# A change to a kernel

A Trainium2 kernel in Tile. Each change is traced through the code before it is run; then its result is given, and at the end why.

## The inputs

From the reference program:

~~~python
D_MODEL = 1024
BATCH = 1
SEQ = 512
DEPTH = 2
DEC_BATCH = 8
DEC_SEQ = 1
PAST_LEN = 1024
PAGE_SIZE = 128
N_AB = (DEPTH + 1) // 2
N_C = DEPTH // 2
D_INNER = 2 * D_MODEL
SSM_HEAD_DIM = 64
SSM_HEADS = D_INNER // SSM_HEAD_DIM
SSM_GROUPS = 4
SSM_STATE = 128
SSM_CONV = 4
SSM_CHUNK = 128
CONV_DIM = D_INNER + 2 * SSM_GROUPS * SSM_STATE
NSA_HEADS = 16
NSA_KV = 2
NSA_HPG = NSA_HEADS // NSA_KV
NSA_HEAD_DIM = 64
CMP_LEN = 32
CMP_STRIDE = 16
CMP_HIDDEN = 128
SLC_LEN = 64
SLC_TOPN = 16
WINDOW = 512
Q_BLOCK = 128
ROPE_THETA = 10000.0
FORCE_SCORE = 1e4
D_CONF = D_MODEL
CONF_CONV = 31
D_FF = 2816
FFN_CONV = 3
EPS = 1e-6
PROJ_SPLITS = (D_INNER, CONV_DIM, SSM_HEADS, NSA_HEADS * NSA_HEAD_DIM,
               2 * NSA_KV * NSA_HEAD_DIM, 2 * NSA_KV * NSA_HEAD_DIM, 2 * NSA_KV * NSA_HEAD_DIM,
               3 * NSA_HEADS)
D_PROJ = sum(PROJ_SPLITS)
D_MIX0 = D_INNER + NSA_HEADS * NSA_HEAD_DIM
kernel_name = 'hybrid_ssd_nsa_conformer_convffn_step'
~~~

The reference program's inputs, by name, type and shape:

~~~text
x_prompt: float32 [1, 512, 1024]
x_sample: float32 [8, 1, 1024]
state_ssm: float32 [1, 8, 32, 64, 128]
state_ssm_conv: float32 [1, 8, 3, 3072]
cache_cmp: float32 [1, 80, 128, 2, 2, 64]
cache_slc: float32 [1, 80, 128, 2, 2, 64]
cache_win: float32 [1, 8, 512, 2, 2, 64]
state_conf_conv: float32 [1, 8, 30, 1024]
state_ffn_conv: float32 [2, 8, 2, 5632]
page_table: int32 [8, 8]
norm_g: float32 [2, 4, 1024]
ab_w_in: float32 [1, 1024, 6992]
ab_conv_w: float32 [1, 4, 3072]
ab_conv_b: float32 [1, 3072]
ab_dt_bias: float32 [1, 32]
ab_a_log: float32 [1, 32]
ab_d_skip: float32 [1, 32]
ab_ssm_norm: float32 [1, 2048]
ab_cmp_pe: float32 [1, 2, 32, 64]
ab_cmp_w1: float32 [1, 2, 2048, 128]
ab_cmp_b1: float32 [1, 2, 128]
ab_cmp_w2: float32 [1, 2, 128, 64]
ab_cmp_b2: float32 [1, 2, 64]
ab_w_out: float32 [1, 3072, 1024]
c_w_pw1: float32 [1, 1024, 2048]
c_b_pw1: float32 [1, 2048]
c_dw_w: float32 [1, 31, 1024]
c_dw_b: float32 [1, 1024]
c_ln_g: float32 [1, 1024]
c_ln_b: float32 [1, 1024]
c_w_pw2: float32 [1, 1024, 1024]
c_b_pw2: float32 [1, 1024]
ffn_w_up: float32 [2, 1024, 5632]
ffn_conv_w: float32 [2, 3, 5632]
ffn_conv_b: float32 [2, 5632]
ffn_w_down: float32 [2, 2816, 1024]
~~~

## The kernel

This version passes the check below. Parts that the changes do not touch are left out, as marked.

~~~python
import math
from contextlib import ExitStack
import numpy as np
import concourse.bass as bass
import concourse.bacc as bacc
import concourse.tile as tile
from concourse import mybir
from concourse._compat import with_exitstack
F32 = mybir.dt.float32
F32R = mybir.dt.float32r
I32 = mybir.dt.int32
AF = mybir.ActivationFunctionType
# ... lines 13 to 15 left out
DRAM = bass.MemoryType.DRAM
D = 1024
KD = 8
S = 512
NB = 8
T = S + NB
PAST = 1024
HALF = ((0, 256), (256, 520))
HEADS = 32
EPS = 1e-6
DFF = 2816
NPAIR = 22
NPHYS = 80
DOWN_GROUPS = ((0, 4), (4, 8), (8, 11), (11, 14), (14, 18), (18, 22))
# ... lines 30 to 35 stand in the diff
def _vec_layout():
    off = 0
    for name, n in (("ng", 64), ("sw", 96), ("sb", 24), ("sn", 16), ("dsk", 16), ("cb1", 2), ("cb2", 2),
                    ("dtb", 1), ("alog", 1), ("bp1", 16), ("dww", 248), ("dwb", 8), ("lng", 8),
                    ("lnb", 8), ("bp2", 8), ("fw", 264), ("fb", 88)):
# ... lines 41 to 53 left out
def _constants():
# ... lines 55 to 62 left out
    sw = np.zeros((128, 128))
# ... lines 64 to 89 left out
def _layout(i):
    A = np.ascontiguousarray
# ... lines 92 to 113 left out
    out["vec"] = A(np.concatenate([v[n] for n in VEC], 1))
    w = i["ab_w_in"][0]
    z0, x0, d0, q0, k0, g0 = 0, 2048, 5120, 5152, 6176, 6944
    zeros = np.zeros((D, 32), w.dtype)
    parts = [w[:, k0:k0 + 768], w[:, q0:q0 + 1024],
             w[:, d0:d0 + 32], zeros, w[:, g0:g0 + 48], zeros[:, :16]]
    for g in range(4):
        parts += [w[:, x0 + 512 * g:x0 + 512 * g + 512], w[:, x0 + 2048 + 128 * g:x0 + 2176 + 128 * g],
# ... lines 122 to 128 stand in the diff
    w = i["c_w_pw1"][0].reshape(KD, 128, 2, 8, 128)
    out["w_pw1"] = A(w.transpose(3, 1, 2, 0, 4)).reshape(8, 128, 2048)
    out["w_pw2"] = A(i["c_w_pw2"][0])
    out["h_sc"] = A(i["state_ssm_conv"][0].reshape(NB, 3, 24, 128).transpose(3, 2, 1, 0)).reshape(128, 24 * 24)
    out["h_cf"] = A(i["state_conf_conv"][0].reshape(NB, 30, 8, 128).transpose(3, 2, 1, 0)).reshape(128, 8 * 240)
    out["h_ff"] = A(i["state_ffn_conv"].reshape(2, NB, 2, 44, 128).transpose(0, 4, 3, 2, 1)).reshape(2, 128, 44 * 16)
    out["st"] = A(i["state_ssm"][0].reshape(NB, 4, 4, 128, 128).transpose(1, 3, 2, 0, 4)).reshape(4, 128, 4096)
    c = i["cache_cmp"][0].reshape(NPHYS, 8, 8, 2, 2, 2, 64)
    out["c_cmp"] = A(c.transpose(0, 3, 6, 4, 5, 2, 1)).reshape(NPHYS * 128, 256)
    c = i["cache_slc"][0].reshape(NPHYS, 128, 2, 128)
# ... lines 139 to 157 left out
def _unpack(o):
    A = np.ascontiguousarray
    y = o["o_y"].reshape(128, KD, T).transpose(2, 1, 0).reshape(T, D)
    yp, ys = A(y[:S])[None], A(y[S:])[:, None]
# ... lines 162 to 180 left out
def step_kernel(ctx: ExitStack, tc: tile.TileContext, I, O, stage=99, dbg=None):
    nc = tc.nc
    cp = ctx.enter_context(tc.tile_pool(name="cp", bufs=1))
    P = {"bk": ctx.enter_context(tc.tile_pool(name="bk", bufs=2)),
         "xp": ctx.enter_context(tc.tile_pool(name="xp", bufs=1))}
    P["raw"] = ctx.enter_context(tc.tile_pool(name="raw", bufs=3, side="right"))
    dp = ctx.enter_context(tc.tile_pool(name="dp", bufs=1, space=DRAM))
# ... lines 188 to 190 left out
    def V(name, j=0):
        o, n = VEC[name]
        return vec[:, o + j:o + j + 1]
# ... lines 194 to 196 left out
    ones = cp.tile([128, 128], F32, name="ones")
# ... lines 198 to 200 left out
    ident, tri = cst0[:, 0:128], cst0[:, 128:256]
    epsT = cp.tile([128, 1], F32, name="epsT")
    nc.vector.memset(epsT, EPS)
    def split(hi, lo, src):
        nc.scalar.activation(hi, src, AF.Copy)
        nc.vector.tensor_sub(lo, src, hi.bitcast(F32))
    def wload(src, n, name, tag):
        res = []
        for j in range(n):
            raw = P["raw"].tile([128, 1024], F32, tag="raw", name="raw_" + name)
            nc.sync.dma_start(raw, src[:, j * 1024:j * 1024 + 1024])
            pool = P["w" + tag]
            hi = pool.tile([128, 1024], F32R, tag="h", name="wh_" + name)
            lo = pool.tile([128, 1024], F32R, tag="l", name="wl_" + name)
            split(hi, lo, raw)
            res.append((hi, lo))
        return res
    def mm3(ps, w, wc, xh, xl, first, last):
        hi, lo = w
        nc.tensor.matmul(ps, hi[:, wc], xh, start=first, stop=False)
        nc.tensor.matmul(ps, hi[:, wc], xl, start=False, stop=False)
        nc.tensor.matmul(ps, lo[:, wc], xh, start=False, stop=last)
    def dense(ps, w, x, hf, c0, c1):
        xh, xl = x[hf]
        cs = slice(c0 - X0[hf], c1 - X0[hf])
        for k in range(KD):
            mm3(ps, w, slice(k * 128, k * 128 + 128), xh[:, k, cs], xl[:, k, cs], k == 0, k == KD - 1)
    def sumsq(wk, ps, src, ks):
# ... lines 229 to 248 stand in the diff
            nc.vector.scalar_tensor_tensor(xf[:, :c1 - c0], src(k), V("ng", (l * 4 + i) * 8 + k), r,
                                           op0=ALU.mult, op1=ALU.mult)
            split(xh[:, k], xl[:, k], xf[:, :c1 - c0])
    def hrows(hf):
        return lambda k: h[:, k, X0[hf]:HALF[hf][1]]
# ... lines 254 to 261 stand in the diff
                                           op0=ALU.mult, op1=ALU.mult)
            nc.vector.tensor_add(h[:, k, c0:c1], h[:, k, c0:c1], t[:, :c1 - c0])
    def acc_half(psp, ws, rhs, f, first, bias=None):
        for m in range(KD):
            ps = psp(f.shape[2])
            for j, (w, (xh, xl)) in enumerate(zip(ws, rhs)):
                mm3(ps, w, slice(m * 128, m * 128 + 128), xh, xl, j == 0, j == len(ws) - 1)
            if not first:
                nc.vector.tensor_add(f[:, m], ps, f[:, m])
            elif bias is None:
                nc.scalar.activation(f[:, m], ps, AF.Copy)
            else:
                nc.scalar.activation(f[:, m], ps, AF.Identity, bias=bias(m))
    def new_x(name, hf):
        n = HALF[hf][1] - X0[hf]
        return tuple(P["xp"].tile([128, KD, n], F32R, tag="x%d%s" % (hf, p), name="x%d%s%s" % (hf, p, name))
                     for p in "hl")
    def new_acc(hf):
        n = HALF[hf][1] - HALF[hf][0]
        return P["fa"].tile([128, KD, n], F32, tag="facc%d" % hf, name="facc%d" % hf)
    def dn(n):
        return P["fp"].tile([128, 512], F32, tag="dn", name="dn", bufs=3)[:, :n]
    def ns(n):
        return P["fp"].tile([128, 512], F32, tag="ns", name="ns", bufs=1)[:, :n]
    def ffn(l, x, after):
        fu = P["fp"]
        facc = {}
        with tc.tile_pool(name="fk%d" % l, bufs=2) as fk:
# ... lines 290 to 339 left out
            last = len(DOWN_GROUPS) - 1
            for gi, (m0, m1) in enumerate(DOWN_GROUPS):
# ... lines 342 to 351 left out
                wd = [wload(I["w_down"][l, m * 128:m * 128 + 128, :], 1, "dn", "d")[0] for m in range(m0, m1)]
                if gi == last:
                    wu = [up(m) for m in range(*skew)]
                for hf in range(2):
                    if gi == last:
                        for m in range(*skew):
                            g[m] = pair(m, (hf,), wu[m - skew[0]], g.get(m))
                    down(wd, [g[m] for m in range(m0, m1)], hf, gi == 0)
# ... lines 360 to 375 stand in the diff
        bk = P["bk"]
        with tc.tile_pool(name="ck", bufs=2) as ck:
            hp = ck.tile([128, 8, NB], F32, name="chp", bufs=1)
            dw = VV("dww").rearrange("p (j m) -> p j m", j=31)
            nc.gpsimd.dma_start(O["o_ch"], I["h_cf"])
            for n in range(2):
                hist = ck.tile([128, 4, 30, NB], F32, tag="chist", name="chist", bufs=1)
                nc.gpsimd.dma_start(hist.rearrange("p a b c -> p (a b c)"), I["h_cf"][:, n * 960:n * 960 + 960])
                nc.gpsimd.tensor_mul(hist, hist, dw[:, 0:30, 4 * n:4 * n + 4].rearrange("p j m -> p m j")[:, :, :, None]
                                     .to_broadcast([128, 4, 30, NB]))
# ... lines 386 to 391 left out
            cv = ck.tile([128, KD, T], F32, name="cv", bufs=1)
            glu = {}
            def gated(m, hfs, ws):
                if m not in glu:
                    glu[m] = ck.tile([128, 30 + T], F32, tag="glu", name="glu", bufs=NGLU)
                    nc.gpsimd.memset(glu[m][:, 0:30], 0.0)
                for s in range(2):
                    ps = fu.tile([128, 1024], F32, tag="up", name="pw1", bufs=2)
                    for hf in hfs:
                        c0, c1 = HALF[hf]
                        dense(ps[:, 256 + c0:256 + c1], ws[s], x, hf, c0, c1)
                    r0, r1 = HALF[hfs[0]][0], HALF[hfs[-1]][1]
                    u = ps[:, 256 + r0:256 + r1]
                    if s == 0:
                        pa = u
                    else:
                        g = glu[m][:, 30 + r0:30 + r1]
                        nc.scalar.activation(g, u, AF.Sigmoid, bias=V("bp1", 8 + m))
                        nc.vector.scalar_tensor_tensor(g, pa, V("bp1", m), g, op0=ALU.add, op1=ALU.mult)
            def conv(m):
# ... lines 412 to 418 left out
                for d in range(taps):
                    n = (30 - d) * 8 + m
                    dh = ck.tile([128, 128], F32R, tag="dh", name="dh", bufs=3)
# ... lines 422 to 450 left out
            for hf, (c0, c1) in enumerate(HALF):
                n = c1 - c0
                y[hf] = new_x("c", hf)
                ps = ns(n)
                for k in range(KD):
                    nc.tensor.matmul(ps, ones, cv[:, k, c0:c1], start=k == 0, stop=k == KD - 1)
                nmu = bk.tile([128, 266], F32, tag="lnv", name="nmu", bufs=1)[:, :n]
                nc.scalar.activation(nmu, ps, AF.Copy, scale=-1.0 / D)
# ... lines 459 to 466 stand in the diff
                    t2 = bk.tile([128, 266], F32, tag="sq", name="sl", bufs=2)[:, :n]
                    nc.scalar.activation(t2, t, AF.Silu, bias=V("lnb", k), scale=V("lng", k))
                    split(y[hf][0][:, k, 0:n], y[hf][1][:, k, 0:n], t2)
            ws = [wload(I["w_pw2"][k * 128:k * 128 + 128, :], 1, "pw2", "u" if k < 4 else "d")[0] for k in range(8)]
            for hf, (c0, c1) in enumerate(HALF):
                f = new_acc(hf)
# ... lines 473 to 479 stand in the diff
            return mp.tile([128, 512], F32, tag="acc", name="acc", bufs=2)[:, :n]
# ... lines 481 to 494 stand in the diff
        ax = ExitStack()
        ap = ax.enter_context(tc.tile_pool(name="ma", bufs=1))
        KH = [ap.tile([128, 1184], F32R, name="KH%d" % g) for g in range(2)]
        KL = [ap.tile([128, 1184], F32R, name="KL%d" % g) for g in range(2)]
        VB = ap.tile([128, 2, 4, 2, 128], F32R, name="VB")
        VC = ap.tile([32, 2, 128], F32R, name="VC")
        vcS = ap.tile([64, NB, 128], F32, name="vcS")
        vnew = ap.tile([64, 128], F32, name="vnew")
        PT = ap.tile([128, 13, 128], F32, name="PT")
        pnT = ap.tile([64, 128], F32, name="pnT")
        idx = ap.tile([128, 64], I32, name="idx")
        p1 = ExitStack()
        tp = p1.enter_context(tc.tile_pool(name="mt", bufs=2))
        x = []
        for hf in range(2):
# ... lines 510 to 535 left out
        for hf in range(2):
            prenorm(P["bk"], lambda n: gen(n, "ns"), hf, lambda k: x[hf][:, k, 0:HALF[hf][1] - X0[hf]], 0, 0, x_in)
        def gather(dst, src, n):
# ... lines 539 to 546 left out
        def dense_rope(mt, name, scale):
            raw = tp.tile([128, T], F32, tag="raw", name=name)
            dst = tp.tile([128, T], F32, tag="rot", name=name + "r")
            for ps, c0, c1 in dense2(mt, name):
                n = c1 - c0
                nc.scalar.activation(raw[:, c0:c1], ps, AF.Copy, scale=scale)
                sw = gen(n, "swap")
# ... lines 554 to 565 left out
        def kv_tile(mt):
# ... lines 567 to 574 left out
            if mt < 2:
                for g in range(2):
                    src = kt[g * 64:g * 64 + 64, 0:S].rearrange("p (c j r) -> p r j c", c=32, j=8)
# ... lines 578 to 600 left out
        bias = tp.tile([128, 2], F32, name="cbias", bufs=1)
# ... lines 602 to 640 left out
        def compress(b):
# ... lines 642 to 644 left out
            cv = ccb.rearrange("p n (v g j c) -> p v j g n c", v=2, g=2, j=8)
            for kv in range(2):
# ... lines 647 to 660 left out
                if kv == 0:
                    nc.tensor.matmul(ps, w2[:, 0:128], hid.rearrange("p g c -> p (g c)"), start=True, stop=True)
                    for g in range(2):
                        sl = slice(g * 64, g * 64 + 64)
                        nc.scalar.activation(kcS[sl, b], ps[sl, g * 64:g * 64 + 64], AF.Identity,
                                             bias=V("cb2", 0)[sl], scale=0.5)
# ... lines 667 to 678 left out
        for ps, c0, c1 in dense2(14, "dtg"):
            nc.scalar.activation(dtg[:, c0:c1], ps, AF.Copy)
        gt = tp.tile([128, 5, 48], F32, name="gt", bufs=1)
        ps = gen(512, "gatesT").rearrange("p (b r) -> p b r", r=64)
# ... lines 683 to 695 left out
        nc.sync.dma_start(hist.rearrange("p a b c -> p (a b c)"), I["h_sc"])
        nc.gpsimd.dma_start(O["o_sh"], I["h_sc"])
        swv = VV("sw").rearrange("p (j m) -> p j m", j=4)
        nc.gpsimd.tensor_mul(hist, hist, swv[:, 0:3, :].rearrange("p j m -> p m j")[:, :, :, None]
                             .to_broadcast([128, 24, 3, NB]))
        nc.vector.tensor_reduce(hp, hist.rearrange("p m j b -> p m b j"), axis=AX.X, op=ALU.add)
        stg = ap.tile([128, 24, 11], F32, name="sstg", bufs=1)
# ... lines 703 to 716 stand in the diff
                                                   op0=ALU.mult, op1=ALU.add)
                nc.vector.tensor_add(c[:, S:T], c[:, S:T], hp[:, m])
                u = c
# ... lines 720 to 732 stand in the diff
        rows = av[:, 0]
        nc.vector.tensor_scalar(v, dtg[0:32], V("dtb")[0:32], None, op0=ALU.add)
        nc.scalar.activation(e, v, AF.Abs)
        nc.scalar.activation(e, e, AF.Exp, scale=-1.0)
        nc.vector.tensor_scalar_add(t, e, 2.0)
# ... lines 738 to 740 left out
        nc.vector.tensor_scalar(t, z, 1.0 / 17, 1.0 / 15, op0=ALU.mult, op1=ALU.add)
# ... lines 742 to 750 left out
        nc.vector.tensor_scalar(e, t, aneg, None, op0=ALU.mult)
        nc.vector.tensor_scalar_mul(z, t, 0.25)
        for c in range(4):
            sl = slice(c * 128, c * 128 + 128)
            nc.vector.tensor_tensor_scan(rows[:, sl], ones[0:32], e[:, sl], 0.0, op0=ALU.mult, op1=ALU.add)
        nc.vector.tensor_copy(rows[:, S:T], e[:, S:T])
        nc.vector.tensor_copy(rows[:, T:528], z[:, S:T])
        nc.sync.dma_start(d_rows, rows)
        ps = gen(256, "rowsT").rearrange("p (a c h) -> p a c h", a=2, c=4)
# ... lines 760 to 766 stand in the diff
        p1.close()
        bp = ExitStack()
        tp = bp.enter_context(tc.tile_pool(name="mb", bufs=2))
        identr = tp.tile([128, 128], F32R, name="identr", bufs=1)
        nc.vector.tensor_copy(identr, ident)
        om, nm_ = CST["maskc"]
        masks = tp.tile([128, 384], F32R, name="masks", bufs=1)
        nc.gpsimd.dma_start(masks, I["cst"][:, om:om + 384])
        maskc, maskd = masks[:, 0:128], masks[:, 128:384]
        def attention(hg):
# ... lines 777 to 779 left out
            for b in range(4):
                nw = 128 * (b + 1)
                QS = tp.tile([128, 4, 128], F32R, tag="QS", name="QS")
                for par in range(2):
                    sl, ot = slice(par * 64, par * 64 + 64), slice(64 - par * 64, 128 - par * 64)
                    src = qh[sl, :, b * 128:b * 128 + 128]
# ... lines 786 to 789 left out
                def scores():
                    return mp.tile([128, 512], F32, tag="sc", name="sc", bufs=3)
# ... lines 792 to 796 left out
                sc = scores()
# ... lines 798 to 811 left out
                mx = tp.tile([128, 3, 4, 2], F32, tag="mx", name="mx", bufs=2)
                Ps = []
                for hh in range(4):
                    if b < 2:
                        sc = scores()
# ... lines 817 to 827 left out
                    else:
                        sv = []
                        for r in range(2):
                            sc = scores()[:, 0:nw]
                            product(sc, hh, 640 * r, 640 * r + nw)
                            nc.tensor.matmul(sc[:, nw - 128:nw], identr, maskd[:, 0:128], start=False, stop=True)
                            nc.vector.tensor_reduce(mx[:, 0, hh, r:r + 1], sc, axis=AX.X, op=ALU.max)
                            nc.vector.tensor_scalar_mul(mx[:, 0, hh, r:r + 1], mx[:, 0, hh, r:r + 1], -1.0)
                            sv.append(sc)
                    pt = tp.tile([128, 2, 512], F32, tag="pt", name="pt", bufs=5)
                    for r in range(2):
                        nc.scalar.activation(pt[:, r, 0:nw], sv[r], AF.Exp, bias=mx[:, 0, hh, r:r + 1],
                                             accum_out=mx[:, 1, hh, r:r + 1])
                    Ps.append(pt)
                nc.vector.reciprocal(mx[:, 2], mx[:, 1])
# ... lines 843 to 850 stand in the diff
                        blocks.append(([p[:, r, n * 128:n * 128 + 128] for p in Ps], 128, VB[:, 1 - r, n, g]))
                po = gen(512, "po")
                for n, (ps4, kn, vb) in enumerate(blocks):
                    pT = gen(512, "pT")
                    for hh in range(4):
                        nc.tensor.transpose(pT[0:kn, hh * 128:hh * 128 + 128], ps4[hh], ident)
                    th = tp.tile([128, 512], F32R, tag="pth", name="pth", bufs=2)
# ... lines 858 to 864 stand in the diff
                for par in range(2):
                    a = po[0:64].rearrange("p (j r k) -> p r j k", j=2, r=2)[:, par]
# ... lines 867 to 933 stand in the diff
                zt = tp.tile([128, T], F32, tag="zt", name="zt", bufs=2)
# ... lines 935 to 941 stand in the diff
                nc.scalar.activation(dec, cl, AF.Exp)
# ... lines 943 to 949 stand in the diff
                for c in range(4):
                    nc.tensor.transpose(ps[:, c * 128:c * 128 + 128], xs[:, c * 128:c * 128 + 128], ident)
                pv = ps.rearrange("p (c h d) -> p c h d", h=2, d=64)
                nc.vector.tensor_mul(xdt, pv, dtT[:, :, hh2][:, :, :, None].to_broadcast([128, 4, 2, 64]))
                nc.vector.tensor_mul(xde, pv, te[:, :, :, None].to_broadcast([128, 4, 2, 64]))
                hst = tp.tile([128, 4, 128], F32, tag="hst", name="hst", bufs=2)
                ps = gen(512, "states")
                for c in range(4):
                    nc.tensor.matmul(ps[:, c * 128:c * 128 + 128], BT[:, c], xde[:, c].rearrange("p h d -> p (h d)"),
                                     start=True, stop=True)
                nc.scalar.activation(hst.rearrange("p c k -> p (c k)"), ps, AF.Copy)
                for c in range(1, 4):
                    for r in range(2):
                        ks = slice(r * 64, r * 64 + 64)
# ... lines 964 to 982 stand in the diff
                nc.vector.scalar_tensor_tensor(y[:, t, 0:S], xs[:, 0:S], V("dsk", 4 * g + t), pd,
                                               op0=ALU.mult, op1=ALU.add)
                tt = tp.tile([128, 384], F32, tag="yt", name="yt", bufs=2)
# ... lines 986 to 1024 stand in the diff
        qa = T1([128, NB, 16], "qa")
        nc.vector.memset(qa, 0.0)
        for g in range(2):
            for r in range(2):
                dst = qa[g * 64:g * 64 + 64].rearrange("p b (g j r) -> p g r j b", g=2, r=2)[:, g, r]
                nc.vector.tensor_copy(dst, qs[r * 64:r * 64 + 64, 4 * g:4 * g + 4])
        sc = [mp.tile([128, 512], F32, tag="sc", name="scS", bufs=3) for _ in range(3)]
        s_c = gen(80, "s_c")
# ... lines 1033 to 1055 left out
        mx = T1([128, 3], "mxs")
# ... lines 1057 to 1067 left out
        ps = gen(128, "pcT")
        nc.tensor.transpose(ps[0:64], pc, ident)
        nc.vector.tensor_copy(pcT, ps[0:64])
        ps = gen(17, "imp")
# ... lines 1072 to 1074 left out
        ps = gen(17, "impg")
# ... lines 1076 to 1111 left out
        ps = gen(256, "pT0")
        nc.tensor.transpose(ps[0:64, 0:128], pc, ident)
        nc.tensor.transpose(ps[0:64, 128:256], pnd.rearrange("p a b -> p (a b)"), ident)
        nc.vector.tensor_copy(PT[0:64, 12], ps[0:64, 0:128])
        nc.vector.tensor_copy(pnT, ps[0:64, 128:256])
        for n in range(3):
            ps = gen(512, "pTs")
            for k in range(4):
                o = (n * 4 + k) * 128
                nc.tensor.transpose(ps[:, k * 128:k * 128 + 128], pk[:, o:o + 128], ident)
            nc.scalar.activation(PT[:, 4 * n:4 * n + 4].rearrange("p a b -> p (a b)"), ps, AF.Copy)
# ... lines 1123 to 1132 stand in the diff
                    for pg in range(4):
                        gather(vt[:, pg], I["c_sv"], b * 8 + n * 4 + pg)
# ... lines 1135 to 1174 stand in the diff
        x, after = boundary("c", 1, 1, 1, 2)
        conformer(x2, after)
        _, after = boundary("d", 1, 3)
        ffn(1, x, after)
    else:
        nc.sync.dma_start(O["o_y"], h.rearrange("p a b -> p (a b)"))
_ARGS = ["x_prompt", "x_sample", "state_ssm", "state_ssm_conv", "cache_cmp", "cache_slc", "cache_win",
         "state_conf_conv", "state_ffn_conv", "page_table", "norm_g", "ab_w_in", "ab_conv_w", "ab_conv_b",
         "ab_dt_bias", "ab_a_log", "ab_d_skip", "ab_ssm_norm", "ab_cmp_pe", "ab_cmp_w1", "ab_cmp_b1",
         "ab_cmp_w2", "ab_cmp_b2", "ab_w_out", "c_w_pw1", "c_b_pw1", "c_dw_w", "c_dw_b", "c_ln_g", "c_ln_b",
         "c_w_pw2", "c_b_pw2", "ffn_w_up", "ffn_conv_w", "ffn_conv_b", "ffn_w_down"]
def kernel(**inputs):
# ... lines 1187 to 1189 left out
    I = {n: nc.dram_tensor("in_" + n, a.shape, mybir.dt.from_np(a.dtype), kind="ExternalInput").ap()
# ... lines 1191 to 1196 left out
~~~

## The check

Each version is built for the chip and then run in the instruction-level simulator with its race detector on. The run must end, and the outputs must be finite and agree with the reference within bounds. A version can fail by a data race, a semaphore race, a deadlock, NaN or inf, wrong values, a read of memory that it has not written, or a refusal by the build. The simulator fills memory that was never written with NaN and refuses most reads of bytes that still belong to an earlier tile. Tile gives a tile its slot at its first write; tiles of one tag take their slots in the order in which the code first writes them, while other ready work may be reordered; a deadlock over slots is found when the kernel is built.

## Change 1, to the kernel above

~~~diff
--- before.py
+++ after.py
@@ -30,6 +30,13 @@
 X0 = (0, 254)
 NEG = -1e30
 XZ0 = 14
+DC_ACT = 1
+YB = 2
+DCB = 3
+WDM = 3
+HOLD = 6
+OS0 = 1
+ACT_NORM = (0, 1, 2)
 PE_TAPS = (10, 8, 8, 8, 8, 10, 14, 18)
 NGLU = 3
 VEC = {}
@@ -122,7 +129,8 @@
                   w[:, x0 + 2560 + 128 * g:x0 + 2688 + 128 * g], w[:, z0 + 512 * g:z0 + 512 * g + 512]]
     w = np.concatenate(parts, 1)
     out["w_in"] = A(w.reshape(KD, 128, 55, 128).transpose(2, 1, 0, 3)).reshape(55, 128, 1024)
-    out["w_out"] = A(i["ab_w_out"][0])
+    w = i["ab_w_out"][0].reshape(3, KD, 128, 8, 128)
+    out["w_out"] = A(w.transpose(0, 3, 2, 1, 4)).reshape(3, 8, 128, 1024)
     w = i["ffn_w_up"].reshape(2, KD, 128, 2, NPAIR, 128)
     out["w_up"] = A(w.transpose(0, 4, 2, 3, 1, 5)).reshape(2, NPAIR, 128, 2048)
     out["w_down"] = A(i["ffn_w_down"])
@@ -229,20 +237,27 @@
         n = ps.shape[-1]
         for k in ks:
             sq = wk.tile([128, 266], F32, tag="sq", name="sq", bufs=2)
-            nc.scalar.activation(sq[:, :n], src(k), AF.Square)
+            last = nc.scalar.activation(sq[:, :n], src(k), AF.Square)
             nc.tensor.matmul(ps, ones, sq[:, :n], start=(k == ks[0]), stop=(k == ks[-1]))
-    def rstd(wk, ps, scale, name):
+        return last
+    def table(last):
+        with tc.issue_after(last.ins):
+            return nc.scalar.preload_act_table_set("natural_log_exp_and_others")
+    def rstd(wk, ps, scale, name, last=None):
         n = ps.shape[-1]
+        if last is not None:
+            last = table(last)
         l = wk.tile([128, 266], F32, tag="lnv", name="lnv", bufs=1)
-        nc.scalar.activation(l[:, :n], ps, AF.Ln, bias=epsT, scale=scale)
         r = wk.tile([128, 266], F32, tag="rs", name=name, bufs=2)
-        nc.scalar.activation(r[:, :n], l[:, :n], AF.Exp, scale=-0.5)
+        with tc.issue_after(last.ins) if last is not None else ExitStack():
+            nc.scalar.activation(l[:, :n], ps, AF.Ln, bias=epsT, scale=scale)
+            nc.scalar.activation(r[:, :n], l[:, :n], AF.Exp, scale=-0.5)
         return r[:, :n]
     def prenorm(wk, psp, hf, src, l, i, x):
         c0, c1 = X0[hf], HALF[hf][1]
         ps = psp(c1 - c0)
-        sumsq(wk, ps, src, range(KD))
-        r = rstd(wk, ps, 1.0 / D, "rs1")
+        last = sumsq(wk, ps, src, range(KD))
+        r = rstd(wk, ps, 1.0 / D, "rs1", last)
         xh, xl = x[hf]
         for k in range(KD):
             xf = wk.tile([128, 266], F32, tag="xf", name="xf", bufs=3)
@@ -254,8 +269,8 @@
     def postnorm(wk, psp, hf, f, l, i):
         c0, c1 = HALF[hf]
         ps = psp(c1 - c0)
-        sumsq(wk, ps, lambda k: f[:, k], range(KD))
-        r = rstd(wk, ps, 1.0 / D, "rs2")
+        last = sumsq(wk, ps, lambda k: f[:, k], range(KD))
+        r = rstd(wk, ps, 1.0 / D, "rs2", last)
         for k in range(KD):
             t = wk.tile([128, 266], F32, tag="xf", name="xf", bufs=3)
             nc.vector.scalar_tensor_tensor(t[:, :c1 - c0], f[:, k], V("ng", (l * 4 + i) * 8 + k), r,
@@ -360,16 +375,16 @@
                     if gi == last:
                         after(hf, facc[hf])
             nc.gpsimd.dma_start(O["o_ff"][l], stg.rearrange("p a b -> p (a b)"))
-    def boundary(name, l, i, l2=None, i2=None):
+    def boundary(name, l, i, l2=None, i2=None, psp=ns):
         x = {}
         def after(hf, f):
-            postnorm(P["bk"], ns, hf, f, l, i)
+            postnorm(P["bk"], psp, hf, f, l, i)
             if l2 is None:
                 c0, c1 = HALF[hf]
                 nc.sync.dma_start(O["o_y"].rearrange("p (k t) -> p k t", k=KD)[:, :, c0:c1], h[:, :, c0:c1])
             else:
                 x[hf] = new_x(name, hf)
-                prenorm(P["bk"], ns, hf, hrows(hf), l2, i2, x)
+                prenorm(P["bk"], psp, hf, hrows(hf), l2, i2, x)
         return x, after
     def conformer(x, after):
         fu = P["fp"]
@@ -459,8 +474,8 @@
                 for k in range(KD):
                     nc.vector.tensor_add(cv[:, k, c0:c1], cv[:, k, c0:c1], nmu)
                 ps = ns(n)
-                sumsq(bk, ps, lambda k: cv[:, k, c0:c1], range(KD))
-                r = rstd(bk, ps, 1.0 / D, "rsl")
+                last = sumsq(bk, ps, lambda k: cv[:, k, c0:c1], range(KD))
+                r = rstd(bk, ps, 1.0 / D, "rsl", last)
                 for k in range(KD):
                     t = bk.tile([128, 266], F32, tag="xf", name="xn", bufs=3)[:, :n]
                     nc.vector.tensor_mul(t, cv[:, k, c0:c1], r)
@@ -473,7 +488,7 @@
                 acc_half(dn, ws, [(y[hf][0][:, k, 0:c1 - c0], y[hf][1][:, k, 0:c1 - c0]) for k in range(8)], f, True,
                          bias=lambda m: V("bp2", m))
                 after(hf, f)
-    def mixer():
+    def mixer(begin):
         mp = P["mp"]
         x_in = {hf: new_x("m", hf) for hf in range(2)}
         def acc(n):
@@ -481,14 +496,14 @@
         def gen(n=512, name="gen"):
             return mp.tile([128, 512], F32, tag="g", name=name, bufs=3)[:, :n]
         mc = ctx.enter_context(tc.tile_pool(name="mc", bufs=1))
-        colc = mc.tile([128, 4, 32], F32, name="colc")
+        col = mc.tile([128, 4, 32], F32, name="col")
         dtT = mc.tile([128, 4, 32], F32, name="dtT")
         gTc = mc.tile([128, 4, 16], F32, name="gTc")
         gTsw = mc.tile([128, 4, 16, 2], F32, name="gTsw")
         gS = mc.tile([128, 3], F32, name="gS")
         d_rows = dp.tile([32, 528], F32, name="d_rows")
         d_gs = dp.tile([8, 48], F32, name="d_gs")
-        d_bc = dp.tile([8, 8, 128], F32, name="d_bc")
+        d_bc = dp.tile([8, 4, 128], F32, name="d_bc")
         d_q = [dp.tile([128, 2, S], F32, name="d_q%d" % n) for n in range(4)]
         d_yn = [dp.tile([128, 2, T], F32, name="d_yn%d" % n) for n in range(4)]
         spill = [dp.tile([128, T], F32, name="spill%d" % n) for n in range(40)]
@@ -703,14 +718,16 @@
         def xz_tile(g, t):
             mt = 15 + 10 * g + t
             u = ap.tile([128, T], F32, tag="u", name="u", bufs=2)
+            m = 4 * g + t if t < 4 else (16 + g if t == 4 else 20 + g)
+            if t < 6:
+                c = ap.tile([128, T], F32, tag="uc", name="uc", bufs=1)
             for ps, c0, c1 in dense2(mt, "xz"):
                 nc.scalar.activation(u[:, c0:c1], ps, AF.Copy)
+                if t < 6:
+                    nc.scalar.activation(c[:, c0:c1], ps, AF.Identity, bias=V("sb", m), scale=V("sw", 3 * 24 + m))
             th = ap.tile([128, T], F32, tag="uth", name="uth", bufs=2)
             if t < 6:
-                m = 4 * g + t if t < 4 else (16 + g if t == 4 else 20 + g)
                 nc.gpsimd.tensor_copy(stg[:, m], u[:, 509:520])
-                c = ap.tile([128, T], F32, tag="uc", name="uc", bufs=1)
-                nc.vector.tensor_scalar(c, u, V("sw", 3 * 24 + m), V("sb", m), op0=ALU.mult, op1=ALU.add)
                 for j in (2, 1, 0):
                     d = 3 - j
                     nc.vector.scalar_tensor_tensor(c[:, d:S], u[:, 0:S - d], V("sw", j * 24 + m), c[:, d:S],
@@ -720,13 +737,12 @@
             nc.scalar.activation(th, u, AF.Tanh, scale=0.5)
             nc.vector.scalar_tensor_tensor(th, th, 1.0, u, op0=ALU.add, op1=ALU.mult)
             nc.sync.dma_start(spill[g * 10 + t], th)
-            if t in (4, 5):
-                k = g + 4 * (t - 4)
+            if t == 4:
                 ps = acc(128)
                 nc.tensor.transpose(ps[0:8], th[:, S:T], ident)
                 r = ap.tile([8, 128], F32, tag="bst", name="bst", bufs=1)
                 nc.vector.tensor_copy(r, ps[0:8])
-                nc.sync.dma_start(d_bc[:, k], r)
+                nc.sync.dma_start(d_bc[:, g], r)
         nsa_sample(mp, gen, C, tp, knew, qs, kcS, PT, pnT, gS, gather)
         av = tp.tile([32, 4, 528], F32, tag="big", name="av")
         v, e, z, t = (av[:, n, 0:T] for n in range(4))
@@ -760,7 +776,7 @@
         for c in range(4):
             nc.tensor.transpose(ps[:, 0, c], rows[:, c * 128:c * 128 + 128], ident[0:32, 0:32])
             nc.tensor.transpose(ps[:, 1, c], z[:, c * 128:c * 128 + 128], ident[0:32, 0:32])
-        nc.vector.tensor_copy(colc, ps[:, 0])
+        nc.vector.tensor_copy(col, ps[:, 0])
         nc.vector.tensor_copy(dtT, ps[:, 1])
         for n in range(XZ0):
             xz_tile(n // 10, n % 10)
@@ -843,8 +859,11 @@
                 nc.vector.tensor_mul(mx[:, 2], mx[:, 2], gTsw[:, b, 4 * hg:4 * hg + 4])
                 for hh in range(4):
                     for r in range(2):
-                        nc.vector.tensor_scalar(Ps[hh][:, r, 0:nw], Ps[hh][:, r, 0:nw], mx[:, 2, hh, r:r + 1], None,
-                                                op0=ALU.mult)
+                        p = Ps[hh][:, r, 0:nw]
+                        if r == 0 and b in ACT_NORM:
+                            nc.scalar.activation(p, p, AF.Copy, scale=mx[:, 2, hh, r:r + 1])
+                        else:
+                            nc.vector.tensor_scalar(p, p, mx[:, 2, hh, r:r + 1], None, op0=ALU.mult)
                 blocks = [([pc[:, hh] for hh in range(4)], 32, VC[:, g])]
                 for n in range(b + 1):
                     for r in range(2):
@@ -858,7 +877,7 @@
                     tl = tp.tile([128, 512], F32R, tag="ptl", name="ptl", bufs=2)
                     split(th[0:kn], tl[0:kn], pT[0:kn])
                     nc.tensor.matmul(po, vb, th[0:kn], start=n == 0, stop=False)
-                    nc.tensor.matmul(po, vb, tl[0:kn], start=False, stop=n == len(blocks) - 1)
+                    last = nc.tensor.matmul(po, vb, tl[0:kn], start=False, stop=n == len(blocks) - 1)
                 tmp = tp.tile([64, 512], F32, tag="otmp", name="otmp", bufs=1)
                 nc.scalar.activation(tmp, po[64:128], AF.Copy)
                 yo = tp.tile([128, 2, 128], F32, tag="yo", name="yo")
@@ -867,67 +886,83 @@
                     bb = tmp.rearrange("p (j r k) -> p r j k", j=2, r=2)[:, par]
                     nc.vector.tensor_add(yo[par * 64:par * 64 + 64], a, bb)
                 nc.sync.dma_start(d_yn[hg][:, :, b * 128:b * 128 + 128], yo)
+                if OS0 <= 4 * hg + b < OS0 + NB:
+                    with tc.issue_after(last.ins):
+                        sample(4 * hg + b - OS0)
+        sample, sample_end = nsa_sample_out(gen, tp, PT, pnT, vcS, vnew, gather, d_yn)
         for hg in range(4):
             attention(hg)
             for n in range(XZ0 + (40 - XZ0) * hg // 4, XZ0 + (40 - XZ0) * (hg + 1) // 4):
                 xz_tile(n // 10, n % 10)
-            if hg == 0:
-                nsa_sample_out(gen, tp, PT, pnT, vcS, vnew, gather, d_yn)
+        sample_end()
         nc.sync.dma_start(O["o_sc"], stg.rearrange("p a b -> p (a b)"))
         bp.close()
         ax.close()
         P["fa"] = ctx.enter_context(tc.tile_pool(name="fa", bufs=1))
         facc = [new_acc(hf) for hf in range(2)]
         sp_ = ExitStack()
-        P["wd"] = sp_.enter_context(tc.tile_pool(name="wdm", bufs=4))
+        wdx = ExitStack()
         tp = sp_.enter_context(tc.tile_pool(name="ms", bufs=1))
-        def wout(k0):
-            return [wload(I["w_out"][k * 128:k * 128 + 128, :], 1, "wo", "d")[0] for k in range(k0, k0 + 4)]
+        def gen2(n=512, name="gen2"):
+            return mp.tile([128, 512], F32, tag="sc", name=name, bufs=3)[:, :n]
+        def out_block(kg, x, m, hf, w, first):
+            c0, c1 = HALF[hf]
+            ps = acc(c1 - c0)
+            dense(ps, w, x, hf, c0, c1)
+            if first:
+                nc.scalar.activation(facc[hf][:, m], ps, AF.Copy)
+            else:
+                nc.vector.tensor_add(facc[hf][:, m], ps, facc[hf][:, m])
+        def wout(kg, m, tag="u"):
+            return wload(I["w_out"][kg, m], 1, "wo", tag)[0]
+        def own(hf):
+            return slice(HALF[hf][0] - X0[hf], HALF[hf][1] - X0[hf])
         sn4 = tp.tile([128, 16], F32, name="sn4")
         nc.vector.tensor_scalar_mul(sn4, VV("sn"), 0.25)
         def nsa_out():
-            yy = [new_x("n", hf) for hf in range(2)]
+            yy = {hf: new_x("n", hf) for hf in range(2)}
             for k in range(8):
                 yt = tp.tile([128, T], F32, tag="zt", name="ynl", bufs=2)
                 nc.sync.dma_start(yt, d_yn[k // 2][:, k % 2])
                 for hf, (c0, c1) in enumerate(HALF):
-                    split(yy[hf][0][:, k, 0:c1 - c0], yy[hf][1][:, k, 0:c1 - c0], yt[:, c0:c1])
-            for n in range(2):
-                ks = range(4 * n, 4 * n + 4)
-                ws = wout(16 + 4 * n)
-                for hf, (c0, c1) in enumerate(HALF):
-                    acc_half(acc, ws, [(yy[hf][0][:, k, 0:c1 - c0], yy[hf][1][:, k, 0:c1 - c0]) for k in ks],
-                             facc[hf], n == 0)
-        def scan_group(g):
+                    split(yy[hf][0][:, k, own(hf)], yy[hf][1][:, k, own(hf)], yt[:, c0:c1])
+            def part(m):
+                w = wout(2, m)
+                for hf in range(2):
+                    out_block(2, yy, m, hf, w, True)
+            return part
+        def scan_group(g, beside):
             hs = slice(g * 8, g * 8 + 8)
-            Bm = tp.tile([128, T], F32, tag="Bm", name="Bm", bufs=1)
-            Cm = tp.tile([128, T], F32, tag="Cm", name="Cm", bufs=1)
+            Bm = tp.tile([128, T], F32, tag="Bm", name="Bm", bufs=2)
+            Cm = tp.tile([128, T], F32, tag="Cm", name="Cm", bufs=2)
             nc.sync.dma_start(Bm, spill[g * 10 + 4])
             nc.sync.dma_start(Cm, spill[g * 10 + 5])
-            Bb = tp.tile([128, 2, NB, 128], F32, tag="Bb", name="Bb", bufs=1)
-            for k in range(2):
-                for b in range(NB):
-                    nc.sync.dma_start(Bb[:, k, b], d_bc[b, 4 * k + g:4 * k + g + 1, :].to_broadcast([128, 128]))
-            BT = tp.tile([128, 4, 128], F32, tag="BT", name="BT", bufs=1)
+            Bb = tp.tile([128, NB, 128], F32, tag="Bb", name="Bb", bufs=2)
+            nc.sync.dma_start(Bb, d_bc[:, g:g + 1, :].rearrange("b o n -> o b n").to_broadcast([128, NB, 128]))
+            bcs = tp.tile([128, 2, NB], F32, tag="bcs", name="bcs", bufs=2)
+            nc.vector.tensor_mul(bcs[:, 0], Bm[:, S:T], Cm[:, S:T])
+            ps = gen2(NB, "bcs")
+            nc.tensor.matmul(ps, ones, bcs[:, 0], start=True, stop=True)
+            nc.vector.tensor_copy(bcs[:, 1], ps)
+            BT = tp.tile([128, 4, 128], F32, tag="BT", name="BT", bufs=2)
             ps = gen(512, "BT")
             for c in range(4):
                 nc.tensor.transpose(ps[:, c * 128:c * 128 + 128], Bm[:, c * 128:c * 128 + 128], ident)
             nc.scalar.activation(BT.rearrange("p c n -> p (c n)"), ps, AF.Copy)
-            cbm = tp.tile([128, 4, 128], F32, tag="cbm", name="cbm", bufs=1)
+            cbm = tp.tile([128, 4, 128], F32, tag="cbm", name="cbm", bufs=2)
             ps = gen(512, "cb")
             for c in range(4):
                 cs = slice(c * 128, c * 128 + 128)
                 nc.tensor.matmul(ps[:, cs], Bm[:, cs], Cm[:, cs], start=True, stop=True)
             nc.vector.tensor_mul(cbm, ps.rearrange("p (c i) -> p c i", c=4), tri[:, None, :].to_broadcast([128, 4, 128]))
-            y = P["xp"].tile([128, 4, T], F32, tag="x0l", name="y")
+            y = tp.tile([128, 4, T], F32, tag="y", name="y", bufs=YB)
             for t in range(4):
                 hh2 = slice(g * 8 + 2 * t, g * 8 + 2 * t + 2)
                 xs = tp.tile([128, T], F32, tag="xs", name="xs", bufs=2)
                 nc.sync.dma_start(xs, spill[g * 10 + t])
                 cum = tp.tile([128, 2, 528], F32, tag="cum", name="cum", bufs=2)
-                for r in range(2):
-                    k = g * 8 + 2 * t + r
-                    nc.sync.dma_start(cum[:, r], d_rows[k:k + 1, :].to_broadcast([128, 528]))
+                k = g * 8 + 2 * t
+                nc.sync.dma_start(cum, d_rows[k:k + 2, :].rearrange("(o h) t -> o h t", o=1).to_broadcast([128, 2, 528]))
                 st0 = tp.tile([128, NB, 128], F32, tag="st0", name="st0", bufs=3)
                 stv = I["st"][g].rearrange("p (t f) -> p t f", t=4)
                 nc.sync.dma_start(st0.rearrange("p b c -> p (b c)"), stv[:, t])
@@ -935,7 +970,7 @@
                 nc.sync.dma_start(zt, spill[g * 10 + 6 + t])
                 cl = cum[:, :, 0:S].rearrange("p h (c k) -> p c h k", k=128)[:, :, :, 127]
                 te = tp.tile([128, 4, 2], F32, tag="te", name="te", bufs=2)
-                nc.vector.tensor_sub(te, cl, colc[:, :, hh2])
+                nc.vector.tensor_sub(te, cl, col[:, :, hh2])
                 nc.scalar.activation(te, te, AF.Exp)
                 nc.vector.tensor_mul(te, te, dtT[:, :, hh2])
                 dec = tp.tile([128, 4, 2], F32, tag="dec", name="dec", bufs=2)
@@ -943,7 +978,7 @@
                 E = tp.tile([128, T], F32, tag="E", name="E", bufs=2)
                 for r in range(2):
                     sl = slice(r * 64, r * 64 + 64)
-                    nc.scalar.activation(E[sl], cum[sl, r, 0:T], AF.Exp)
+                    nc.scalar.activation(E[sl, 128:T], cum[sl, r, 128:T], AF.Exp)
                 xdt = tp.tile([128, 4, 2, 64], F32, tag="xdt", name="xdt", bufs=2)
                 xde = tp.tile([128, 4, 2, 64], F32, tag="xde", name="xde", bufs=2)
                 ps = gen(512, "xT")
@@ -964,19 +999,22 @@
                         nc.vector.scalar_tensor_tensor(hst[:, c, ks], hst[:, c - 1, ks], dec[:, c, r:r + 1],
                                                        hst[:, c, ks], op0=ALU.mult, op1=ALU.add)
                 nc.sync.dma_start(O["o_sp"][g][:, t * 128:t * 128 + 128], hst[:, 3])
-                pd = gen(512, "yd")
+                pd = gen2(512, "yd")
                 for r in range(2):
-                    dc = tp.tile([128, 4, 128], F32, tag="dc", name="dc", bufs=3)
+                    dc = tp.tile([128, 4, 128], F32, tag="dc", name="dc", bufs=DCB)
                     for c in range(4):
-                        nc.vector.tensor_scalar(dc[:, c], cum[:, r, c * 128:c * 128 + 128],
-                                                colc[:, c, g * 8 + 2 * t + r:g * 8 + 2 * t + r + 1], 0.0,
-                                                op0=ALU.subtract, op1=ALU.min)
-                    nc.scalar.activation(dc, dc, AF.Exp)
+                        ci, cj = cum[:, r, c * 128:c * 128 + 128], k + r
+                        if r < DC_ACT:
+                            nc.scalar.activation(dc[:, c], ci, AF.Relu, bias=col[:, c, cj:cj + 1], scale=-1.0)
+                        else:
+                            nc.vector.tensor_scalar(dc[:, c], ci, col[:, c, cj:cj + 1], 0.0,
+                                                    op0=ALU.subtract, op1=ALU.min)
+                    nc.scalar.activation(dc, dc, AF.Exp, scale=-1.0 if r < DC_ACT else 1.0)
                     nc.vector.tensor_mul(dc, dc, cbm)
                     for c in range(4):
                         nc.tensor.matmul(pd[r * 64:r * 64 + 64, c * 128:c * 128 + 128], xdt[:, c, r], dc[:, c],
                                          start=True, stop=True)
-                po = gen(512, "yo")
+                po = gen2(512, "yo")
                 for c in range(1, 4):
                     cs = slice(c * 128, c * 128 + 128)
                     nc.tensor.matmul(po[:, cs], hst[:, c - 1], Cm[:, cs], start=True, stop=True)
@@ -986,39 +1024,75 @@
                 nc.vector.tensor_mul(tt, po[:, 128:512], E[:, 128:512])
                 nc.gpsimd.tensor_add(y[:, t, 128:S], y[:, t, 128:S], tt)
                 dtx = tp.tile([128, NB], F32, tag="dtx", name="dtx", bufs=2)
-                ys = tp.tile([128, NB], F32, tag="ys", name="ys", bufs=2)
+                ys = tp.tile([128, 2, NB], F32, tag="ys", name="ys", bufs=2)
                 for r in range(2):
                     sl = slice(r * 64, r * 64 + 64)
                     nc.vector.tensor_mul(dtx[sl], xs[sl, S:T], cum[sl, r, T:528])
+                hT = tp.tile([128, NB, 128], F32, tag="hT", name="hT", bufs=1)
+                for n in range(2):
+                    ps = gen2(512, "hT")
+                    for b in range(4):
+                        nc.tensor.transpose(ps[:, b * 128:b * 128 + 128], st0[:, 4 * n + b], ident)
+                    nc.scalar.activation(hT[:, 4 * n:4 * n + 4].rearrange("p b k -> p (b k)"), ps, AF.Copy)
+                ps = gen(NB, "hC")
                 for b in range(NB):
-                    tb = tp.tile([128, 128], F32, tag="tb", name="tb", bufs=2)
-                    nc.scalar.activation(tb, Bb[:, 0, b], AF.Copy, scale=dtx[:, b:b + 1])
+                    nc.tensor.matmul(ps[:, b:b + 1], hT[:, b], Cm[:, S + b:S + b + 1], start=True, stop=True)
+                nc.vector.tensor_mul(ys[:, 0], ps, E[:, S:T])
+                nc.vector.tensor_mul(ys[:, 1], dtx, bcs[:, 1])
+                nc.vector.tensor_add(ys[:, 0], ys[:, 0], ys[:, 1])
+                for b in range(NB):
+                    tb = tp.tile([128, 128], F32, tag="tb", name="tb", bufs=3)
+                    nc.scalar.activation(tb, Bb[:, b], AF.Copy, scale=dtx[:, b:b + 1])
                     nc.vector.scalar_tensor_tensor(st0[:, b], st0[:, b], E[:, S + b:S + b + 1], tb,
                                                    op0=ALU.mult, op1=ALU.add)
-                    tj = tp.tile([128, 128], F32, tag="tj", name="tj", bufs=2)
-                    nc.vector.scalar_tensor_tensor(tj, st0[:, b], 1.0, Bb[:, 1, b], op0=ALU.mult, op1=ALU.mult,
-                                                   accum_out=ys[:, b:b + 1])
                 nc.sync.dma_start(O["o_ss"][g].rearrange("p (t f) -> p t f", t=4)[:, t],
                                   st0.rearrange("p b c -> p (b c)"))
-                nc.vector.scalar_tensor_tensor(y[:, t, S:T], xs[:, S:T], V("dsk", 4 * g + t), ys,
+                nc.vector.scalar_tensor_tensor(y[:, t, S:T], xs[:, S:T], V("dsk", 4 * g + t), ys[:, 0],
                                                op0=ALU.mult, op1=ALU.add)
                 nc.vector.tensor_mul(y[:, t], y[:, t], zt)
-            ws = wout(4 * g)
+                beside(t)
+            ys_[g] = y
+        ys_ = {}
+        def gated(g, yx):
+            y = ys_.pop(g)
             for hf, (c0, c1) in enumerate(HALF):
-                ghl = P["xp"].tile([128, 2, 4, c1 - c0], F32R, tag="x%dh" % hf, name="ghl")
                 ps = gen(c1 - c0, "yn")
-                sumsq(P["bk"], ps, lambda k: y[:, k, c0:c1], range(4))
-                r = rstd(P["bk"], ps, 1.0 / (512 * 16), "rsg")
+                last = sumsq(P["bk"], ps, lambda k: y[:, k, c0:c1], range(4))
+                r = rstd(P["bk"], ps, 1.0 / (512 * 16), "rsg", last if g == 0 and hf == 0 else None)
                 for t in range(4):
                     nc.vector.scalar_tensor_tensor(y[:, t, c0:c1], y[:, t, c0:c1], sn4[:, 4 * g + t:4 * g + t + 1], r,
                                                    op0=ALU.mult, op1=ALU.mult)
-                    split(ghl[:, 0, t], ghl[:, 1, t], y[:, t, c0:c1])
-                acc_half(acc, ws, [(ghl[:, 0, t], ghl[:, 1, t]) for t in range(4)], facc[hf], False)
-        nsa_out()
-        for g in range(4):
-            scan_group(g)
+                    split(yx[hf][0][:, 4 * (g % 2) + t, own(hf)], yx[hf][1][:, 4 * (g % 2) + t, own(hf)],
+                          y[:, t, c0:c1])
+        part = nsa_out()
+        for kg in range(2):
+            for g in (2 * kg, 2 * kg + 1):
+                def beside(t):
+                    if g % 2 == 0:
+                        part(2 * t)
+                        part(2 * t + 1)
+                scan_group(g, beside)
+                if g % 2 == 0:
+                    yx = {hf: new_x("s", hf) for hf in range(2)}
+                gated(g, yx)
+            if kg == 0:
+                def part(m, yx=yx):
+                    w = wout(0, m)
+                    for hf in range(2):
+                        out_block(0, yx, m, hf, w, False)
         sp_.close()
-        return facc
+        P["wd"] = wdx.enter_context(tc.tile_pool(name="wdm", bufs=WDM, side="right"))
+        after = begin(lambda n: gen(n, "ns"))
+        for m in range(HOLD, 8):
+            w = wout(1, m)
+            for hf in range(2):
+                out_block(1, yx, m, hf, w, False)
+        ws = [wout(1, m, "d" if m < WDM else "u") for m in range(HOLD)]
+        for hf in range(2):
+            for m in range(HOLD):
+                out_block(1, yx, m, hf, ws[m], False)
+            after(hf, facc[hf])
+        wdx.close()
     def nsa_sample(mp, gen, C, tp, knew, qs, kcS, PT, pnT, gS, gather):
         def T1(shape, name):
             return tp.tile(shape, F32, name=name, bufs=1)
@@ -1123,10 +1197,10 @@
     def nsa_sample_out(gen, tp, PT, pnT, vcS, vnew, gather, d_yn):
         ys = tp.tile([128, KD, NB], F32, name="ysS", bufs=1)
         oT = tp.tile([128, NB, 16], F32, name="oT", bufs=1)
-        for b in range(NB):
-            ps = gen(128, "osum")[0:16]
+        def step(b):
+            ps = gen(16, "osum")
             bs = slice(b * 16, b * 16 + 16)
-            nc.tensor.matmul(ps, PT[0:63, 12, bs], vcS[0:63, b], start=True, stop=False)
+            nc.tensor.matmul(ps, vcS[0:63, b], PT[0:63, 12, bs], start=True, stop=False)
             for n in range(3):
                 vt = tp.tile([128, 4, 128], F32, tag="vt", name="vt", bufs=3)
                 if n < 2:
@@ -1135,40 +1209,40 @@
                 else:
                     nc.sync.dma_start(vt.rearrange("p a b -> p (a b)"), I["c_wv"][b])
                 for k in range(4):
-                    nc.tensor.matmul(ps, PT[:, 4 * n + k, bs], vt[:, k], start=False, stop=False)
-            nc.tensor.matmul(ps, pnT[:, bs], vnew, start=False, stop=True)
-            ob = tp.tile([16, 128], F32, tag="ob", name="ob")
-            nc.scalar.activation(ob, ps, AF.Copy)
-            ps = gen(16, "obT")
-            nc.tensor.transpose(ps, ob, ident[0:16, 0:16])
+                    nc.tensor.matmul(ps, vt[:, k], PT[:, 4 * n + k, bs], start=False, stop=False)
+            nc.tensor.matmul(ps, vnew, pnT[:, bs], start=False, stop=True)
             nc.vector.tensor_copy(oT[:, b], ps)
-        pv = oT.rearrange("p b (g j r) -> p g r j b", g=2, r=2)
-        for g in range(2):
-            for r in range(2):
-                nc.vector.tensor_copy(ys[r * 64:r * 64 + 64, 4 * g:4 * g + 4], pv[g * 64:g * 64 + 64, g, r])
-        for n in range(4):
-            nc.sync.dma_start(d_yn[n][:, :, S:T], ys[:, 2 * n:2 * n + 2])
+        def end():
+            pv = oT.rearrange("p b (g j r) -> p g r j b", g=2, r=2)
+            for g in range(2):
+                for r in range(2):
+                    nc.vector.tensor_copy(ys[r * 64:r * 64 + 64, 4 * g:4 * g + 4], pv[g * 64:g * 64 + 64, g, r])
+            for n in range(4):
+                nc.sync.dma_start(d_yn[n][:, :, S:T], ys[:, 2 * n:2 * n + 2])
+        return step, end
+    x = {}
+    def begin(psp):
+        nonlocal h, x
+        h = ctx.enter_context(tc.tile_pool(name="hpool", bufs=1)).tile([128, KD, T], F32, name="h")
+        for c0, c1 in HALF:
+            nc.sync.dma_start(h[:, :, c0:c1], I["x"][:, :, c0:c1])
+        x, after = boundary("a", 0, 1, 0, 2, psp)
+        return after
     if stage != 1:
         with tc.tile_pool(name="wum", bufs=3, side="right") as P["wu"], \
                 tc.tile_pool(name="mp", bufs=1, space=PSUM) as P["mp"]:
-            facc = mixer()
+            mixer(begin)
     else:
         nc.scalar.dma_start(vec[:, 64:], I["vec"][:, 64:])
         P["fa"] = ctx.enter_context(tc.tile_pool(name="fa", bufs=1))
+        begin(None)
     P["fp"] = ctx.enter_context(tc.tile_pool(name="fp", bufs=1, space=PSUM))
     P["wu"] = ctx.enter_context(tc.tile_pool(name="wuf", bufs=4, side="right"))
     P["wd"] = ctx.enter_context(tc.tile_pool(name="wdf", bufs=5))
-    hpool = ctx.enter_context(tc.tile_pool(name="hpool", bufs=1))
-    h = hpool.tile([128, KD, T], F32, name="h")
-    for c0, c1 in HALF:
-        nc.sync.dma_start(h[:, :, c0:c1], I["x"][:, :, c0:c1])
-    x, after = boundary("a", 0, 1, 0, 2)
-    for hf in range(2):
-        if stage == 1:
+    if stage == 1:
+        for hf in range(2):
             x[hf] = new_x("a", hf)
             prenorm(P["bk"], ns, hf, hrows(hf), 0, 2, x)
-        else:
-            after(hf, facc[hf])
     if stage != 3:
         x2, after = boundary("b", 0, 3, 1, 0)
         ffn(0, x, after)
~~~

### Trace

1. The diff in order.
- New constants YB=2, DCB=3, WDM=3, HOLD=6, OS0=1, DC_ACT=1 and ACT_NORM.
- `w_out` is re-laid as [3,8,128,1024].
- `sumsq` returns its last Square. `rstd` preloads a table and orders Ln and Exp behind it. `boundary` takes `psp`.
- `colc` becomes `col`; `d_bc` shrinks to [8,4,128].
- `xz_tile` fills `uc` from PSUM on ScalarE.
- Part of the softmax normalisation moves to ScalarE.
- `nsa_sample_out` becomes `step`/`end`, with `step` called inside attention.
- The output projection becomes `out_block` per (kg, m, hf). `scan_group` gets `beside`, double buffers, PSUM tag "sc", and a new sample path (`hT`, `bcs`).
- `begin` creates `h` inside the mixer scope; `wdm` moves to the right side.

2. Weight layout. `reshape(3, KD, 128, 8, 128)` is [kg,k,p,m,c]; the transpose gives [kg,m,p,k,c]. `wload(I["w_out"][kg, m], 1, ...)` reads 128x1024, and `dense` takes columns k*128..+128, i.e. rows kg*1024+k*128+p. NSA rows began at 16*128=2048, which is kg=2. `gated` writes k=4*(g%2)+t: g=3, t=3 gives kg=1, k=7, old row block 15. The indices agree.

3. Columns. `own(1)` is 2..266 of a 266-wide tile, and `dense` uses c0-X0 = 256-254 = 2 up to 266. Half 0 is 0..256. Columns 0 and 1 of half 1 are never written, but never read by `out_block` either.

4. Can the bufs=1 `x0h..x1l` tiles block each other? `yy` is read by `part(2*t)` and `part(2*t+1)` in scan_group(0), so m=0..7 is done when `yx` is first written in gated(0). The kg=0 `yx` is consumed in scan_group(2) through `part(m, yx=yx)`, before the new one is written in gated(2). The kg=1 tile's half 0 is read for m=6,7 and then m=0..5 before `after(0)` writes `x0h`; half 1 likewise. Each release lies earlier in program order than the write that needs it.

5. Held weights. m=6,7 pass through tag "u" and finish. Then m=0,1,2 take three "d" slots and m=3,4,5 three "u" slots, with bufs 3 and 3. Nothing else asks for those tags before both halves end, and `raw` is freed after each split. The count exactly fits.

6. PSUM. acc 2 + g 3 + sc 3 makes eight banks. Per t, "sc" takes yd, yo, hT, hT. yd and yo hold two slots, hT the third; the second hT needs one of the three freed, by the readers of yd, of yo or of the first hT, and none of these depends on a later slot. `hC` is eight one-column groups in one bank, each `start=True, stop=True`. The Trainium skill's PSUM page says such a start clears bits over the bank, not data, so earlier columns survive.

7. Sample arithmetic. Old: C·(E*s + dtx*B). New: `hT[:, b]` is [n,hd] and `Cm[:, S+b]` is [n,1], giving s·C; multiplied by E, plus dtx times B·C. `ones` sums B·C over partitions and broadcasts it. Factors: B, C and xs are doubled and z is quartered, so dtx is 0.5, B·C is 4, the product 2, equal to the doubled s·C. `ys[:, 0]` is set before `y[:, t, S:T]` reads it. The transposes read `st0` before its in-place update; Tile tracks that ordering.

8. `E` is now written only at 128:T. Are 0:128 read? Readers are `E[:, 128:512]`, `E[:, S:T]` and `E[:, S + b:S + b + 1]`. None.

9. Decay. Relu(-cum+col), then Exp with scale -1, equals exp(min(cum-col,0)). The other branch keeps scale 1. `col` has its writer, `tensor_copy(col, ps[:, 0])`. `cj = k + r` uses k=8g+2t; no loop between rebinds k.

10. Broadcast loads. `d_bc[:, g]` gets the t==4 tile, the B part old `Bb[:, 0]` held. The source becomes [0,128],[512,8],[1,128] for a [128,8,128] tile. `cum` reads two adjacent rows of `d_rows` into [128,2,528]. Shapes match, the last dimension is contiguous, and the destination partition is dim 0.

11. `xz_tile`. `c` receives Identity(sw*ps+sb) per chunk, the same affine as the removed tensor_scalar. The chunks of `dense2`, left out, already filled all of `u`. For `t < 6` each PSUM tile now has two ScalarE readers, both tracked. `uc` with bufs=1 waits only for the previous tile's readers. `stg` still copies raw `u` before `u = c`.

12. Sample output. `matmul(ps, vcS[0:63, b], PT[0:63, 12, bs])` gives [128,16], the transpose of the former [16,128]; the k loop and the vnew/pnT term follow the same swap, and `oT[:, b]` is [128,16]. Calls occur for 4*hg+b from 1 to 8, so b=0..7. `sample_end` follows them and writes S:T of each `d_yn` before `nsa_out` loads. The `issue_after` edge points to an earlier matmul and makes no cycle.

13. Space in the scan stage, in bytes. The `ms` pool: zt 4160, Bm and Cm 8320, Bb 8192, BT and cbm 8192, y 16640, xs 4160, cum 8448, st0 12288, E 4160, xdt, xde and hst 12288, dc 6144, yt 3072, hT 4096, tb 1536, small ones about 500: roughly 102200. Others: bk 8512, xp 33408, raw 12288, wum 24576, fa 16640, mc 1800, cp near 5100: roughly 102300. Together about 204500, against about 208 KiB by the skill's SBUF page. `cp` rests partly on left-out lines, but the margin is over 6 KB.

14. Pool nesting. `sp_` closes before `hpool` and `wdm` open; `wdm` lies above `wum` on the right and `wdx.close()` precedes the end of the with. `mc`, `fa` and `hpool` stay in `ctx` on the left. `h` is loaded in both halves before postnorm, and prenorm half 1 reads columns 254 and 255 that half 0 already updated.

15. Names. `begin` says `nonlocal h, x`. `x = {}` stands in front. The old binding of `h` in `step_kernel` is removed, and none is printed; lines 188 to 190 and their neighbours are left out, so whether one binds `h` cannot be settled. Without it Python would refuse the file.

16. Operands. Copy with a [P,1] scale already serves in `tb`; Identity and Relu take [128,1] biases. `preload_act_table_set` names a set with both exp and ln, and the Trainium skill's ScalarE page lists it.

17. The riskiest access is the reuse of the `x` slots across yy, yx and the boundary tiles; the order in `out_block` before `after(hf, facc[hf])` closes it. The remaining doubt is the binding of `h`. The printed arithmetic, slots and space hold, so a pass is forecast.

Verdict before the run: it passes the check (chance of passing: 75 in 100).

### Result

The version passed the check.

## Why change 1 passed

A near version produced NaN or inf:

~~~text
NonfiniteError: dt.float32@cum_9566_set+528:[[1056, 128], [1, 128]]_acted has 1342 nonfinite elements, 8.19091796875%
~~~

From that version to this one:

~~~diff
--- before.py
+++ after.py
@@ -31,10 +31,11 @@
 NEG = -1e30
 XZ0 = 14
+DC_ACT = 1
 YB = 2
 DCB = 3
 WDM = 3
-HOLD = 4
+HOLD = 6
 OS0 = 1
-ACT_NORM = (0, 1, 2, 3)
+ACT_NORM = (0, 1, 2)
 PE_TAPS = (10, 8, 8, 8, 8, 10, 14, 18)
 NGLU = 3
@@ -496,5 +497,5 @@
             return mp.tile([128, 512], F32, tag="g", name=name, bufs=3)[:, :n]
         mc = ctx.enter_context(tc.tile_pool(name="mc", bufs=1))
-        ncol = mc.tile([128, 4, 32], F32, name="ncol")
+        col = mc.tile([128, 4, 32], F32, name="col")
         dtT = mc.tile([128, 4, 32], F32, name="dtT")
         gTc = mc.tile([128, 4, 16], F32, name="gTc")
@@ -776,5 +777,5 @@
             nc.tensor.transpose(ps[:, 0, c], rows[:, c * 128:c * 128 + 128], ident[0:32, 0:32])
             nc.tensor.transpose(ps[:, 1, c], z[:, c * 128:c * 128 + 128], ident[0:32, 0:32])
-        nc.vector.tensor_scalar_mul(ncol, ps[:, 0], -1.0)
+        nc.vector.tensor_copy(col, ps[:, 0])
         nc.vector.tensor_copy(dtT, ps[:, 1])
         for n in range(XZ0):
@@ -970,5 +971,5 @@
                 cl = cum[:, :, 0:S].rearrange("p h (c k) -> p c h k", k=128)[:, :, :, 127]
                 te = tp.tile([128, 4, 2], F32, tag="te", name="te", bufs=2)
-                nc.vector.tensor_add(te, cl, ncol[:, :, hh2])
+                nc.vector.tensor_sub(te, cl, col[:, :, hh2])
                 nc.scalar.activation(te, te, AF.Exp)
                 nc.vector.tensor_mul(te, te, dtT[:, :, hh2])
@@ -1003,7 +1004,12 @@
                     dc = tp.tile([128, 4, 128], F32, tag="dc", name="dc", bufs=DCB)
                     for c in range(4):
-                        nc.scalar.activation(dc[:, c], cum[:, r, c * 128:c * 128 + 128], AF.Exp,
-                                             bias=ncol[:, c, k + r:k + r + 1])
-                    nc.vector.scalar_tensor_tensor(dc, dc, 1.0, cbm, op0=ALU.min, op1=ALU.mult)
+                        ci, cj = cum[:, r, c * 128:c * 128 + 128], k + r
+                        if r < DC_ACT:
+                            nc.scalar.activation(dc[:, c], ci, AF.Relu, bias=col[:, c, cj:cj + 1], scale=-1.0)
+                        else:
+                            nc.vector.tensor_scalar(dc[:, c], ci, col[:, c, cj:cj + 1], 0.0,
+                                                    op0=ALU.subtract, op1=ALU.min)
+                    nc.scalar.activation(dc, dc, AF.Exp, scale=-1.0 if r < DC_ACT else 1.0)
+                    nc.vector.tensor_mul(dc, dc, cbm)
                     for c in range(4):
                         nc.tensor.matmul(pd[r * 64:r * 64 + 64, c * 128:c * 128 + 128], xdt[:, c, r], dc[:, c],
~~~

The place most easily broken is the decay factor `dc`. `cum` holds running sums of a negative quantity within each chunk, so cum minus `col` is positive wherever the output position precedes the source, and it can be large there. Those entries are needed only as something finite that the mask in `cbm` turns to zero.

The passing code bounds the exponent before the exponential. With r=0, `AF.Relu` with `bias=col[...]`, `scale=-1.0` gives max(col − cum, 0), and the Exp scales it by -1. With r=1, `op0=ALU.subtract, op1=ALU.min` against 0.0 comes first. Neither Exp sees a positive argument, so `dc` lies between 0 and 1.

The near version ran `AF.Exp` straight on `cum` with `bias=ncol[...]` and clamped the result afterwards with `op0=ALU.min`. Its message names an activated read of `cum` with row 1056 = 2·528 and 128 columns; 1342 of 128·128 = 16384 is 8.19091796875%. That shape fits this Exp, not the `E` Exp, which reads 64 partitions.

The later min would have turned inf into 1 and the mask into 0, so finite outputs are likely, but that was not run. The deciding rule is the stated check, by which NaN or inf fails a version; the message names an activation's result, not an output. The clamp before Exp comes from the code. The kernel before the change also clamped first.

The trace in hindsight. The forecast was right. Step 9 decided it: it showed that the Relu route with Exp scale -1 "equals exp(min(cum-col,0))" and that the other branch "keeps scale 1", without naming that branch's clamp. It stopped at equality and did not say that an unclamped exponential would overflow; step 17 named the `x` slot reuse as the riskiest access instead.

The space sums recount to about 102200 and 102300 bytes against about 208 KiB.

Steps 11, 13 and 15 rested partly on left-out lines: `dense2`, the rest of `cp`, and the binding of `h`. The pass settles that the file is accepted with `nonlocal h, x`, that the pools fit, and that no slot deadlock is found in the build. It settles nothing about the chip.

To carry over. When a change moves a masked decay's subtraction and clamp to another engine or fuses them into the exponential, check that the argument is bounded before Exp for the masked entries too. A min or mask afterwards does not remove an inf that the check sees on the way.
